# A change to a kernel

A Trainium2 kernel in raw Bass. Each change is traced through the code before it is run; then its result is given, and at the end why.

## The inputs

From the reference program:

~~~python
D_MODEL = 1024
BATCH = 1
SEQ = 512
DEPTH = 2
N_MIXERS = 2
N_SGU_LAYERS = (DEPTH + 1) // 2
N_SWA_LAYERS = DEPTH // 2
CHUNK = 128
SGU_WIDTH = 2 * D_MODEL
SGU_GROUPS = 16
SGU_GROUP_DIM = SGU_WIDTH // SGU_GROUPS
HEAD_DIM = 64
N_HEADS = D_MODEL // HEAD_DIM
N_KV_HEADS = 4
KV_GROUP = N_HEADS // N_KV_HEADS
WINDOW = 128
BLOCK = WINDOW
REL_BUCKETS = 32
REL_MAX_DIST = 128
D_FF = 2816
CONV_WIDTH = 3
EPS = 1e-6
kernel_name = "hybrid_sgu_swa_convffn"
_drawn_inputs = setup_inputs
def setup_inputs(seed: int = 0) -> dict:
    key = jax.random.key(seed)
    ks = jax.random.split(key, 20)
    f32 = jnp.float32
    nrm = lambda k, shape, scale: jax.random.normal(k, shape, f32) * scale
    return {
        "x": nrm(ks[0], (BATCH, SEQ, D_MODEL), 1.0),
        "mix_norm": 1.0 + nrm(ks[1], (DEPTH, D_MODEL), 0.05),
        "ffn_norm": 1.0 + nrm(ks[2], (DEPTH, D_MODEL), 0.05),
        "sgu_w_in": nrm(ks[3], (N_SGU_LAYERS, D_MODEL, 2 * SGU_WIDTH), D_MODEL ** -0.5),
        "sgu_v_gain": 1.0 + nrm(ks[4], (N_SGU_LAYERS, SGU_WIDTH), 0.05),
        "sgu_w_s": nrm(ks[5], (N_SGU_LAYERS, SGU_GROUPS, CHUNK, CHUNK), CHUNK ** -0.5),
        "sgu_b_s": 1.0 + nrm(ks[6], (N_SGU_LAYERS, SGU_GROUPS, CHUNK), 0.05),
        "sgu_w_out": nrm(ks[7], (N_SGU_LAYERS, SGU_WIDTH, D_MODEL), SGU_WIDTH ** -0.5),
        "attn_w_qkv": nrm(ks[8], (N_SWA_LAYERS, D_MODEL, (N_HEADS + 2 * N_KV_HEADS) * HEAD_DIM), D_MODEL ** -0.5),
        "attn_q_gain": 1.0 + nrm(ks[9], (N_SWA_LAYERS, HEAD_DIM), 0.05),
        "attn_k_gain": 1.0 + nrm(ks[10], (N_SWA_LAYERS, HEAD_DIM), 0.05),
        "attn_sinks": nrm(ks[11], (N_SWA_LAYERS, N_HEADS), 0.5),
        "attn_w_o": nrm(ks[12], (N_SWA_LAYERS, N_HEADS * HEAD_DIM, D_MODEL), (N_HEADS * HEAD_DIM) ** -0.5),
        "rel_bias": nrm(ks[13], (REL_BUCKETS, N_HEADS), 0.5),
        "ffn_w_up": nrm(ks[14], (DEPTH, D_MODEL, 2 * D_FF), D_MODEL ** -0.5),
        "ffn_conv_w": nrm(ks[15], (DEPTH, CONV_WIDTH, 2 * D_FF), CONV_WIDTH ** -0.5),
        "ffn_conv_b": nrm(ks[16], (DEPTH, 2 * D_FF), 0.02),
        "ffn_w_down": nrm(ks[17], (DEPTH, D_FF, D_MODEL), D_FF ** -0.5),
    }
def setup_inputs(seed=0):
    import zlib
    import numpy as np
    out = dict(_drawn_inputs(seed))
    spreads = {}
    factors = {'sgu_v_gain': 2.731,
     'attn_q_gain': 8.0,
     'attn_k_gain': 8.0,
     'attn_sinks': 64.0,
     'ffn_conv_b': 3.251}
    for name, (base, spread) in spreads.items():
        noise = np.random.default_rng([zlib.crc32(name.encode()), seed]).standard_normal(out[name].shape)
        drawn = base * np.exp(spread * noise) if base else spread * noise
        out[name] = __import__('jax').numpy.asarray(drawn.astype(out[name].dtype))
    for name, factor in factors.items():
        out[name] = (out[name] * factor).astype(out[name].dtype)
    return out
~~~

## The kernel

This version passes the check below. Parts that the changes do not touch are left out, as marked.

~~~python
import math
from contextlib import ExitStack
import numpy as np
import concourse.bass as bass
from concourse import mybir
F32 = mybir.dt.float32
F32R = mybir.dt.float32r
ALU = mybir.AluOpType
ACT = mybir.ActivationFunctionType
AX_X = mybir.AxisListType.X
P = 128
D_MODEL = 1024
SEQ = 512
KT = D_MODEL // P
TT = SEQ // P
GROUPS = 16
HEADS = 16
KV_HEADS = 4
HD = 64
D_FF = 2816
PAIRS = D_FF // P
BUCKETS = 32
MAX_DIST = 128
EPS = 1e-6
MASKED = -1e30
CHUNK = 1024
C_V = 0
C_U = C_V + 16
C_OUT = C_U + 16
C_UP0 = C_OUT + 2 * KT
C_DN0 = C_UP0 + 2 * PAIRS
C_KV = C_DN0 + 3 * KT
C_Q = C_KV + 4
C_WO = C_Q + KT
C_UP1 = C_WO + KT
C_DN1 = C_UP1 + 2 * PAIRS
CHUNKS = C_DN1 + 3 * KT
RING = 4
RAW = 2
AHEAD = 3
G_V, G_U, G_UP0, G_KV, G_UP1 = 0, 16, 32, 76, 80
A_S, A_OUT, A_DN0, A_WO, A_DN1 = 0, 16, 24, 32, 40
MISC = 7
B_S, B_T, B_O, B_Q = 0, 2, 4, 6
PC_MIX, PC_FFN, PC_VG, PC_CONV = 0, 2 * KT, 4 * KT, 4 * KT + GROUPS
PC_ALL = PC_CONV + 2 * 2 * PAIRS * 4
PR_QG, PR_KG, PR_SINK, PR_ALL = 0, HD, 2 * HD, 2 * HD + HEADS
SLOT_Q, SLOT_K, SLOT_V, SLOT_P = 0, 8, 10, 13
P_RING = 4
S_RING = 3
UNITS = KT * TT
Q_EARLY = 2
STEPS = 4 * (KT - Q_EARLY) + 16
LAG_T, LAG_PV, LAG_O = 2, 4, 6
def rolled(eng, n, body):
    body(0, True, n == 1)
    if n > 3:
        with eng.Fori(1, n - 1) as i:
            body(i, False, False)
    else:
        for i in range(1, n - 1):
            body(i, False, False)
    if n > 1:
        body(n - 1, False, True)
def build(nc, x_t, stream, cols, rows, ws_t, b_s, rel, onehot, masked, out_t):
    ctx = ExitStack()
    with ctx:
        def sb(name, shape, dt=F32):
            return ctx.enter_context(nc.sbuf_tensor(name, shape, dt))
        def sem(name):
            return ctx.enter_context(nc.semaphore(name))
        ps = ctx.enter_context(nc.psum_tensor("ps", [P, 8, 512], F32))
        h = sb("h", [P, KT, SEQ])
        hn_h = sb("hn_h", [P, KT, SEQ], F32R)
        hn_l = sb("hn_l", [P, KT, SEQ], F32R)
        act_h = sb("act_h", [P, PAIRS, SEQ], F32R)
        act_l = sb("act_l", [P, PAIRS, SEQ], F32R)
        raw = sb("raw", [P, RAW, CHUNK])
        w_h = sb("w_h", [P, RING, CHUNK], F32R)
        w_l = sb("w_l", [P, RING, CHUNK], F32R)
# ... lines 81 to 97 left out
        r_q = sb("r_q", [P, 64])
        soft = sb("soft", [P, 6, 2 * UNITS])
# ... lines 100 to 113 left out
        at_s = work[:, 4096:5632].rearrange("p (r x n) -> p r x n", r=S_RING, x=2)
        kv = work[:, 0:2048].rearrange("p (t n) -> p t n", t=TT)
        kv_sq = work[:, 2048:2560].rearrange("p (r n) -> p r n", r=2)
        q_sq = r_row
# ... lines 118 to 121 left out
        v_h = act_h[:, SLOT_V:SLOT_V + 3, :].rearrange("p s n -> p (s n)")
        v_l = act_l[:, SLOT_V:SLOT_V + 3, :].rearrange("p s n -> p (s n)")
        def v_parts(v, t):
            return v[:, t * 384:(t + 1) * 384].rearrange("p (c z d) -> p c z d", c=2, z=3)[:, :, 0:3:2, :]
        def v_zeros(v):
            return v.rearrange("p (m z d) -> p m z d", m=2 * TT, z=3)[:, :, 1, :]
        lines = nc.dram_tensor("rel_lines", (HEADS, P, 384), F32, kind="Internal").ap()
# ... lines 129 to 138 left out
        hi_split = sem("hi_split")
        lo_split = sem("lo_split")
        chunk_used = sem("chunk_used")
        main_free = sem("main_free")
# ... lines 143 to 145 left out
        halves_ready = sem("halves_ready")
# ... lines 147 to 155 left out
        mean_ready = sem("mean_ready")
        r_ready = sem("r_ready")
# ... lines 158 to 182 left out
        prod_hi = sem("prod_hi")
        prod_lo = sem("prod_lo")
        kv_full = sem("kv_full")
        v_padded = sem("v_padded")
        vv_hi = sem("vv_hi")
        vv_lo = sem("vv_lo")
        k_squared = sem("k_squared")
# ... lines 190 to 195 left out
        kt_hi = sem("kt_hi")
        kt_lo = sem("kt_lo")
        q_hi = sem("q_hi")
        q_squared = sem("q_squared")
        q_free = sem("q_free")
# ... lines 201 to 205 left out
        q_scaled = sem("q_scaled")
# ... lines 207 to 210 left out
        s_biased = sem("s_biased")
# ... lines 212 to 217 left out
        rden = sem("rden")
        p_scaled = sem("p_scaled")
        p_turned = sem("p_turned")
        p_hi = sem("p_hi")
        p_lo = sem("p_lo")
        o_full = sem("o_full")
        o_hi = sem("o_hi")
        o_lo = sem("o_lo")
        block = ctx.enter_context(nc.Block())
        def operand_blocks(kb):
            return slice(kb * P, (kb + 1) * P)
        def q_bank(j):
            return 1 if j == 1 else B_Q
        def filler_chunk(u):
            if u % 4 or u >= STEPS:
                return None
            return C_Q + Q_EARLY + u // 4 if u // 4 < KT - Q_EARLY else C_WO + u // 4 - (KT - Q_EARLY)
        def settle(eng):
            eng.wait_ge(params_landed, 16)
        @block.sync
        def _(sp):
            def load(c, slot, again):
                if again:
                    sp.wait_ge(lo_split, c - RAW + 1)
                sp.dma_start(raw[:, slot, :], stream[c]).then_inc(raw_landed[slot], 16)
            sp.dma_start(colp[:], cols).then_inc(params_landed, 16)
            for d in range(KT):
                sp.dma_start(h[:, d, :], x_t[d]).then_inc(x_landed[d], 16)
                if d % 2 == 1 and d < 2 * RAW:
                    load(d // 2, d // 2, False)
            sp.dma_start(rowp[:], rows.partition_broadcast(P)).then_inc(rows_landed, 16)
            with sp.Fori(1, CHUNKS // RAW) as i:
                for k in range(RAW):
                    load(RAW * i + k, k, True)
            for d in range(KT):
                sp.wait_ge(out_free, A_DN1 + d + 1)
                sp.dma_start(out_t[d], h[:, d, :]).then_inc(out_stored, 16)
            sp.wait_ge(out_stored, 16 * KT)
        @block.gpsimd
        def _(pool):
# ... lines 258 to 267 left out
            def root(n_sem, n, dst, width, done):
                pool.wait_ge(n_sem, n)
                pool.tensor_tensor(dst, mean[:, 0:width], half_neg[:, 0:width], ALU.pow)\
                    .then_inc(done, 1)
# ... lines 272 to 278 left out
            def mask(g, s, turn):
                pool.wait_ge(ws_landed[s], 16 * (turn + 1))
                settle(pool)
                pool.affine_select(out=ring_w[:, s, :], in_=ring_w[:, s, :], compare_op=ALU.is_ge, fill=0.0,
                                   base=0, pattern=[[1, P]], channel_multiplier=-1).then_inc(ws_masked, 1)
# ... lines 284 to 294 left out
                    mask(4 * i + s, s, i)
            root(mean_ready, 2, r_col[:], TT, r_ready)
            root(mean_ready, 3, r_col[:], TT, r_ready)
            root(k_mean, 1, r_k[:], TT * KV_HEADS, rk_ready)
            for j in range(KT):
                part = slice(8 * j, 8 * j + 8)
                pool.wait_ge(q_mean, j + 1)
                pool.tensor_tensor(r_q[:, part], mean[:, part], half_neg[:, part], ALU.pow).then_inc(q_pow, 1)
            root(mean_ready, 4, r_col[:], TT, r_ready)
        @block.scalar
        def _(act):
            def tick(c, slot):
                if isinstance(c, int) and c + AHEAD >= CHUNKS:
                    return
                split(c + AHEAD, (slot + AHEAD) % RING, True)
# ... lines 310 to 322 left out
            def project(n, base, a_base, chunks, gain_col):
                per = {3: 4, 2: 2, 1: 4}[chunks]
                def body(i, first, last):
                    for dd in range(per):
                        d = i * per + dd
                        for k in range(chunks):
                            tick(base + (i * per + dd) * chunks + k, (dd * chunks + k) % RING)
                        if n < 4:
                            spread_hi(n, d, colp[:, gain_col + d:gain_col + d + 1] if isinstance(d, int)
                                      else colp[:, bass.ds(gain_col + d, 1)], out_free, a_base + d + 1,
                                      first and dd == 0)
                rolled(act, KT // per, body)
# ... lines 335 to 421 left out
            project(2, C_DN0, A_DN0, 3, PC_MIX + KT)
            for q in range(4):
                tick(C_KV + q, q)
            act.wait_ge(v_padded, 2)
            for t in range(TT):
                act.wait_ge(main_free, G_KV + t + 1)
                act.activation(v_parts(v_h, t), kv[:, t, 256:512].rearrange("p (c x d) -> p c x d", c=2, x=2),
# ... lines 429 to 431 left out
                act.activation(kv_sq[:, t % 2, :], kv[:, t, 0:256], ACT.Square).then_inc(k_squared, 1)
            def q_part(j):
                act.wait_ge(chunk_used, C_Q + j + 1)
                act.activation(act_h[:, SLOT_Q + j, :], ps[:, q_bank(j), :], ACT.Copy).then_inc(q_hi, 1)
                if j >= 1:
                    act.wait_ge(q_summed, j)
                act.activation(q_sq[:], ps[:, q_bank(j), :], ACT.Square).then_inc(q_squared, 1)
            def load_bias(c):
                heads = slice(8 * c, 8 * c + 8)
                act.dma_start(at_bias[:, heads, :],
                              bass.AP(lines.tensor, P - 1 + c * 8 * P * 384, [[383, P], [P * 384, 8], [1, 256]]))\
                    .then_inc(bias_landed[c], 16)
            tick(C_Q, 0)
            q_part(0)
            tick(C_Q + 1, 1)
            act.wait_ge(lines_stored, 16)
            act.wait_ge(vv_lo, TT)
            act.wait_ge(k_normed, TT)
            load_bias(0)
            q_part(1)
            for c in range(2):
                act.wait_ge(k_turned, 4 * c + 4)
                act.activation(act_h[:, SLOT_K + c, :], ps[:, B_O + c, :], ACT.Copy).then_inc(kt_hi, 1)
            load_bias(1)
            def attend(u):
                if filler_chunk(u) is not None:
                    tick(filler_chunk(u), filler_chunk(u) % RING)
                if u % 4 == 0 and 1 <= u // 4 < KT - Q_EARLY + 1:
                    q_part(u // 4 + Q_EARLY - 1)
                if u < UNITS:
                    first_key = P if u % TT == 0 else 0
                    act.wait_ge(sink_off, u + 1)
                    for x in range(2):
                        s = at_s[:, u % S_RING, x, first_key:]
                        act.activation(s, s, ACT.Exp, bias=soft[:, 0, 2 * u + x:2 * u + x + 1],
                                       accum_out=soft[:, 2, 2 * u + x:2 * u + x + 1]).then_inc(p_exp, 1)
                    act.activation(soft[:, 3, 2 * u:2 * u + 2], soft[:, 1, 2 * u:2 * u + 2], ACT.Exp)\
                        .then_inc(sink_exp, 1)
                if LAG_T <= u < UNITS + LAG_T:
                    w = u - LAG_T
                    first_half = 256 if w % TT == 0 else 0
                    act.wait_ge(p_turned, w + 1)
                    if w >= P_RING:
                        act.wait_ge(o_full, w - P_RING + 1)
                    act.activation(act_h[:, SLOT_P + w % P_RING, first_half:], ps[:, B_T + w % 2, first_half:],
                                   ACT.Copy).then_inc(p_hi, 1)
                w = u - LAG_O + 1
                if w % TT == TT - 1 and 0 <= w < UNITS:
                    act.wait_ge(o_full, w + 1)
                    act.activation(act_h[:, w // TT, :], ps[:, B_O + w // TT % 2, :], ACT.Copy).then_inc(o_hi, 1)
            for u in range(STEPS):
                attend(u)
            for j in range(KT // 2):
# ... lines 485 to 490 left out
        def _(dve):
            def tick(c, slot):
                if isinstance(c, int) and c + AHEAD >= CHUNKS:
                    return
                split(c + AHEAD, (slot + AHEAD) % RING)
# ... lines 496 to 511 left out
            def spread_lo(n, d, gain, first):
                gain_lo(n, d, gain)
                add_squares(n, d, first)
            def finish_norm(n, c, row):
                tick(c, 0)
                dve.wait_ge(col_summed, n + 1)
                dve.tensor_scalar(mean[:, 0:TT], ps[:, MISC, 0:TT], 1.0 / D_MODEL, EPS, ALU.mult, ALU.add)\
                    .then_inc(mean_ready, 1)
                dve.wait_ge(r_ready, n + 1)
                if row is None:
                    return
                dve.tensor_tensor(diag, ident[:].unsqueeze(1).broadcast_to([P, TT, P]),
                                  r_col[:].unsqueeze(2).broadcast_to([P, TT, P]), ALU.mult)\
                    .then_inc(diag_ready, 1)
                tick(c + 1, 1)
                dve.wait_ge(row_spread, row + 1)
                dve.tensor_copy(r_row[:], ps[:, MISC, :]).then_inc(row_ready, 1)
                dve.wait_ge(row_ready, row + 1)
            def project(n, base, a_base, chunks, gain_col):
                per = {3: 4, 2: 2, 1: 4}[chunks]
                def body(i, first, last):
                    for dd in range(per):
                        d = i * per + dd
                        for k in range(chunks):
                            tick(base + (i * per + dd) * chunks + k, (dd * chunks + k) % RING)
                        dve.wait_ge(chunk_used, base + (d + 1) * chunks)
                        dve.tensor_tensor(h[:, d, :], ps[:, 4 + dd % 2, :], h[:, d, :], ALU.add)\
                            .then_inc(out_free, 1)
                        if n < 4:
                            dve.wait_ge(out_free, a_base + d + 1)
                            spread_lo(n, d, colp[:, bass.ds(gain_col + d, 1)], first and dd == 0)
                rolled(dve, KT // per, body)
# ... lines 544 to 685 left out
            finish_norm(2, C_KV, None)
            dve.tensor_tensor(r2_col[:], r_col[:], r_col[:], ALU.mult).then_inc(rx_ready, 1)
            dve.tensor_scalar(r8_col[:], r_col[:], HD ** -0.5, None, ALU.mult).then_inc(rx_ready, 1)
            dve.memset(v_zeros(v_h).bitcast(F32), 0.0).then_inc(v_padded, 1)
            dve.memset(v_zeros(v_l).bitcast(F32), 0.0).then_inc(v_padded, 1)
            for q in range(1, 4):
                tick(C_KV + q, q)
            for t in range(TT):
# ... lines 694 to 720 left out
                                  ALU.mult).then_inc(k_normed, 1)
            def q_lo(j):
                dve.wait_ge(q_squared, j + 1)
                dve.tensor_tensor(act_l[:, SLOT_Q + j, :], ps[:, q_bank(j), :],
                                  act_h[:, SLOT_Q + j, :].bitcast(F32), ALU.subtract).then_inc(q_free, 1)
            def q_means(j):
                part = slice(8 * j, 8 * j + 8)
                two = lambda x: x.rearrange("p (t x) -> p t x", t=TT)
                dve.wait_ge(q_summed, j + 1)
                dve.wait_ge(rx_ready, 2)
                dve.tensor_tensor(two(r_q[:, part]), two(ps[:, MISC, part]),
                                  r2_col[:].unsqueeze(2).broadcast_to([P, TT, 2]), ALU.mult).then_inc(q_scaled, 1)
                dve.wait_ge(q_scaled, j + 1)
                dve.tensor_scalar(mean[:, part], r_q[:, part], 1.0 / HD, EPS, ALU.mult, ALU.add)\
                    .then_inc(q_mean, 1)
            def q_factors(j):
                part = slice(8 * j, 8 * j + 8)
                two = lambda x: x.rearrange("p (t x) -> p t x", t=TT)
                dve.wait_ge(q_pow, j + 1)
                dve.tensor_tensor(two(r_q[:, part]), two(r_q[:, part]),
                                  r8_col[:].unsqueeze(2).broadcast_to([P, TT, 2]), ALU.mult).then_inc(rq_ready, 1)
            q_lo(0)
            tick(C_Q + 1, 1)
            q_means(0)
            q_lo(1)
            for c in range(2):
                dve.wait_ge(kt_hi, c + 1)
                dve.tensor_tensor(act_l[:, SLOT_K + c, :], ps[:, B_O + c, :],
                                  act_h[:, SLOT_K + c, :].bitcast(F32), ALU.subtract).then_inc(kt_lo, 1)
            q_factors(0)
            q_means(1)
            q_factors(1)
            def attend(u):
                if filler_chunk(u) is not None:
                    tick(filler_chunk(u), filler_chunk(u) % RING)
                late = u - 4 * (KT - Q_EARLY) - 1
                if late >= 0 and late % 2 == 1:
                    d = late // 2
                    if d % 2:
# ... lines 760 to 762 left out
                    dve.tensor_tensor(h[:, d, :], ps[:, B_Q + d % 2, :], h[:, d, :], ALU.add)\
                        .then_inc(wo_added, 1)
                if u < UNITS:
                    j, n = u // TT, u % TT
                    first_key = P if n == 0 else 0
                    if n == 0:
                        dve.wait_ge(rq_ready, j + 1)
# ... lines 770 to 773 left out
                    col = 8 * j + 2 * n
                    for x in range(2):
                        dve.scalar_tensor_tensor(out=at_s[:, u % S_RING, x, first_key:],
                                                 in0=ps[:, B_S + x, first_key:256],
                                                 scalar=r_q[:, col + x:col + x + 1],
                                                 in1=at_bias[:, 2 * j + x, first_key:],
                                                 op0=ALU.mult, op1=ALU.add).then_inc(s_biased, 1)
# ... lines 781 to 798 left out
                    dve.wait_ge(m_ready, u + 1)
                    dve.tensor_tensor(soft[:, 1, two], soft[:, 0, two],
                                      rowp[:, PR_SINK + 2 * j:PR_SINK + 2 * j + 2], ALU.add).then_inc(sink_off, 1)
                if 1 <= u < UNITS + 1:
                    first_key = P if w % TT == 0 else 0
                    dve.wait_ge(rden, w + 1)
                    for x in range(2):
                        s = at_s[:, w % S_RING, x, first_key:]
                        dve.tensor_scalar(s, s, soft[:, 5, 2 * w + x:2 * w + x + 1], None, ALU.mult)\
                            .then_inc(p_scaled, 1)
                if u % 4 == 0 and 1 <= u // 4 < KT - Q_EARLY + 1:
                    q_lo(u // 4 + Q_EARLY - 1)
                if u % 4 == 1 and 1 <= u // 4 < KT - Q_EARLY + 1:
                    q_means(u // 4 + Q_EARLY - 1)
                if u % 4 == 2 and 1 <= u // 4 < KT - Q_EARLY + 1:
                    q_factors(u // 4 + Q_EARLY - 1)
                w = u - LAG_T - 1
                if 0 <= w < UNITS:
                    first_half = 256 if w % TT == 0 else 0
                    dve.wait_ge(p_hi, w + 1)
                    dve.tensor_tensor(act_l[:, SLOT_P + w % P_RING, first_half:], ps[:, B_T + w % 2, first_half:],
                                      act_h[:, SLOT_P + w % P_RING, first_half:].bitcast(F32), ALU.subtract)\
                        .then_inc(p_lo, 1)
                w = u - LAG_O
                if w % TT == TT - 1 and 0 <= w < UNITS:
                    j = w // TT
                    dve.wait_ge(o_hi, j + 1)
                    dve.tensor_tensor(act_l[:, j, :], ps[:, B_O + j % 2, :], act_h[:, j, :].bitcast(F32),
                                      ALU.subtract).then_inc(o_lo, 1)
            for u in range(STEPS + 1):
                attend(u)
            for j in range(KT // 2):
                tick(C_WO + 4 + j, j)
                dve.wait_ge(wo_added, KT)
                for d in (2 * j, 2 * j + 1):
# ... lines 834 to 843 left out
        def _(pe):
            def mm3(dst, stat_h, stat_l, mov_h, mov_l, start, stop):
                pe.matmul(dst, stat_h, mov_h, start=start, stop=False)
                pe.matmul(dst, stat_h, mov_l, start=False, stop=False)
                return pe.matmul(dst, stat_l, mov_h, start=False, stop=stop)
            def norm_sums(n):
                pe.wait_ge(sq_added, KT * (n + 1))
                for t in range(TT):
                    m = pe.matmul(ps[:, MISC, t:t + 1], sq_sum[:, t * P:(t + 1) * P], ones[:, 0:1],
                                  start=True, stop=True)
                m.then_inc(col_summed, 1)
# ... lines 855 to 885 left out
            def project(base, a_base, chunks, tiles, slot0, ready, r_base, per_tile):
                per = {3: 4, 2: 2, 1: 4}[chunks]
                def body(i, first, last):
                    for dd in range(per):
                        d = i * per + dd
                        a = a_base + d
                        pe.wait_ge(out_free, a - 1)
                        for part in range(chunks):
                            c = base + (i * per + dd) * chunks + part
                            slot = (dd * chunks + part) % RING
                            pe.wait_ge(lo_split, c + 1)
                            for k in range(8 * part, min(8 * part + 8, tiles)):
                                if first and dd == 0:
                                    pe.wait_ge(ready, r_base + per_tile * (k + 1))
                                b = operand_blocks(k % 8)
                                m = mm3(ps[:, 4 + dd % 2, :], w_h[:, slot, b], w_l[:, slot, b],
                                        act_h[:, slot0 + k, :], act_l[:, slot0 + k, :],
                                        k == 0, k == tiles - 1)
                            m.then_inc(chunk_used, 1)
                rolled(pe, KT // per, body)
            def ffn_up(n, base, g_base):
                def body(i, first, last):
                    for k in range(4):
                        pe.wait_ge(main_free, g_base + 4 * i + k - 3)
                        tile_chunk(base + 4 * i + k, k, k, n, first and k == 0)
                        if first and k == 0:
                            norm_sums(n)
                        if first and k == 1:
                            norm_row((n + 1) // 2)
                rolled(pe, PAIRS // 2, body)
# ... lines 916 to 954 left out
                    norm_sums(2)
            def q_sums(j):
                pe.wait_ge(q_squared, j + 1)
                pe.wait_ge(q_scaled, j) if j >= 1 else pe.wait_ge(halves_ready, 3)
                for t in range(TT):
                    m = pe.matmul(ps[:, MISC, j * 8 + 2 * t:j * 8 + 2 * t + 2], q_sq[:, t * P:(t + 1) * P],
                                  halves[:], start=True, stop=True)
                m.then_inc(q_summed, 1)
            def q_quarter(j, q):
                c = C_Q + j
                if q == 0:
                    pe.wait_ge(lo_split, c + 1)
                    if j == 1:
                        pe.wait_ge(main_free, G_KV + 2)
                    elif j >= 2:
                        pe.wait_ge(q_free, j)
                for k in (2 * q, 2 * q + 1):
                    b = operand_blocks(k)
                    m = mm3(ps[:, q_bank(j), :], w_h[:, c % RING, b], w_l[:, c % RING, b], hn_h[:, k, :],
                            hn_l[:, k, :], k == 0, k == KT - 1)
                if q == 3:
                    m.then_inc(chunk_used, 1)
            def wo_quarter(w):
                c, d = C_WO + w // 4, w // 2
                if w == 0:
                    pe.wait_ge(o_lo, 4)
                    pe.wait_ge(q_free, KT)
                if w == 2:
                    pe.wait_ge(q_scaled, KT)
                if w % 4 == 0:
                    pe.wait_ge(lo_split, c + 1)
                if w % 2 == 0 and d >= 2:
                    pe.wait_ge(wo_added, d - 1)
                for k in (2 * (w % 2), 2 * (w % 2) + 1):
                    b = operand_blocks(4 * (d % 2) + k)
                    m = mm3(ps[:, B_Q + d % 2, :], w_h[:, c % RING, b], w_l[:, c % RING, b], act_h[:, k, :],
                            act_l[:, k, :], k == 0, k == 3)
                if w % 2 == 1:
                    m.then_inc(chunk_used if d % 2 else wo_half, 1)
            def turn_k(c):
                for t in range(TT):
                    pe.wait_ge(k_normed, t + 1)
                    pe.transpose(ps[:, B_O + c, t * P:(t + 1) * P], k_n[:, t, c * P:(c + 1) * P], ident[:])\
                        .then_inc(k_turned, 1)
            for q in range(4):
                q_quarter(0, q)
            for q in range(4):
                q_quarter(1, q)
                if q == 0:
                    q_sums(0)
            pe.wait_ge(out_free, A_DN0 + KT)
            turn_k(0)
            turn_k(1)
            q_sums(1)
            def attend(u):
                if u % 4 == 1 and 1 <= u // 4 < KT - Q_EARLY + 1:
                    q_sums(u // 4 + Q_EARLY - 1)
                w = u - LAG_T
                if 0 <= w < UNITS:
                    pe.wait_ge(p_scaled, 2 * w + 2)
                    if w >= 2:
                        pe.wait_ge(p_lo, w - 1)
                    for half in range(1 if w % TT == 0 else 0, 2):
                        for x in range(2):
                            m = pe.transpose(ps[:, B_T + w % 2, (2 * half + x) * P:(2 * half + x + 1) * P],
                                             at_s[:, w % S_RING, x, half * P:(half + 1) * P], ident[:])
                    m.then_inc(p_turned, 1)
                if u < UNITS:
                    j, n = u // TT, u % TT
                    if u == 0:
                        pe.wait_ge(kt_lo, 2)
                        pe.wait_ge(q_free, 2)
                    elif n == 0:
                        pe.wait_ge(q_free, j + 1)
                    if u >= 1:
                        pe.wait_ge(s_biased, 2 * u)
                    first_key = P if n == 0 else 0
                    keys = slice((n - 1) * P + first_key, (n + 1) * P)
                    q = slice(n * P, (n + 1) * P)
                    for x in range(2):
                        part = slice(x * HD, (x + 1) * HD)
                        m = mm3(ps[:, B_S + x, first_key:256], act_h[part, j, q], act_l[part, j, q],
                                act_h[part, SLOT_K + j // 4, keys], act_l[part, SLOT_K + j // 4, keys], True, True)
                    m.then_inc(s_full, 1)
                w = u - LAG_PV
                if 0 <= w < UNITS:
                    j, n = w // TT, w % TT
                    pe.wait_ge(p_lo, w + 1)
                    if w == 0:
                        pe.wait_ge(vv_lo, TT)
                    if n == 0 and j >= 2:
                        pe.wait_ge(o_lo, j - 1)
                    terms = [(half, x) for half in ([1] if n == 0 else [0, 1]) for x in range(2)]
                    for half, x in terms:
                        v = (n - 1 + half) * 384 + j // 4 * 192 + x * HD
                        pt = slice(half * 256 + x * P, half * 256 + (x + 1) * P)
                        m = mm3(ps[:, B_O + j % 2, n * P:(n + 1) * P], v_h[:, v:v + P], v_l[:, v:v + P],
                                act_h[:, SLOT_P + w % P_RING, pt], act_l[:, SLOT_P + w % P_RING, pt],
                                (half, x) == terms[0], (half, x) == terms[-1])
                    m.then_inc(o_full, 1)
                f = u - 4 * (KT - Q_EARLY)
                if f < 0:
                    q_quarter(u // 4 + Q_EARLY, u % 4)
                else:
                    wo_quarter(f)
            for u in range(STEPS):
                attend(u)
            for j in range(KT // 2):
# ... lines 1063 to 1089 left out
def kernel(**inputs):
# ... lines 1091 to 1102 left out
    def by_token(w):
        n = w.shape[1]
        return w.reshape(4, 2, P, n // 512, 512).transpose(3, 0, 2, 1, 4).reshape(-1, P, CHUNK)
    def by_halves(w):
        return w.reshape(2, 4, P, 4, 2, P).transpose(0, 3, 2, 4, 1, 5).reshape(-1, P, CHUNK)
# ... lines 1108 to 1141 left out
    args = [nc.dram_tensor(k, v.shape, F32, kind="ExternalInput").ap() for k, v in arrays.items()]
    args.append(nc.dram_tensor("out_t", (KT, P, SEQ), F32, kind="ExternalOutput").ap())
# ... lines 1144 to 1147 left out
~~~

## The check

Each version is built for the chip and then run in the instruction-level simulator with its race detector on. The run must end, and the outputs must be finite and agree with the reference within bounds. A version can fail by a data race, a semaphore race, a deadlock, NaN or inf, wrong values, a read of memory that it has not written, or a refusal by the build. The simulator fills memory that was never written with NaN and refuses most reads of bytes that still belong to an earlier tile.

## Change 1, to the kernel above

~~~diff
--- before.py
+++ after.py
@@ -45,13 +45,14 @@
 PC_MIX, PC_FFN, PC_VG, PC_CONV = 0, 2 * KT, 4 * KT, 4 * KT + GROUPS
 PC_ALL = PC_CONV + 2 * 2 * PAIRS * 4
 PR_QG, PR_KG, PR_SINK, PR_ALL = 0, HD, 2 * HD, 2 * HD + HEADS
-SLOT_Q, SLOT_K, SLOT_V, SLOT_P = 0, 8, 10, 13
+SLOT_Q, SLOT_K, SLOT_V, SLOT_P = 0, 8, 12, 15
 P_RING = 4
 S_RING = 3
 UNITS = KT * TT
-Q_EARLY = 2
-STEPS = 4 * (KT - Q_EARLY) + 16
-LAG_T, LAG_PV, LAG_O = 2, 4, 6
+Q_EARLY = 3
+WO_STEP = 24
+STEPS = WO_STEP + 16
+LAG_T, LAG_PV, LAG_O = 3, 5, 6
 def rolled(eng, n, body):
     body(0, True, n == 1)
     if n > 3:
@@ -183,7 +184,7 @@
         prod_hi = sem("prod_hi")
         prod_lo = sem("prod_lo")
         kv_full = sem("kv_full")
-        v_padded = sem("v_padded")
+        padded = sem("padded")
         vv_hi = sem("vv_hi")
         vv_lo = sem("vv_lo")
         k_squared = sem("k_squared")
@@ -226,12 +227,17 @@
         block = ctx.enter_context(nc.Block())
         def operand_blocks(kb):
             return slice(kb * P, (kb + 1) * P)
-        def q_bank(j):
-            return 1 if j == 1 else B_Q
         def filler_chunk(u):
-            if u % 4 or u >= STEPS:
+            if u % 4 or u >= STEPS or 4 * (KT - Q_EARLY) <= u < WO_STEP:
                 return None
-            return C_Q + Q_EARLY + u // 4 if u // 4 < KT - Q_EARLY else C_WO + u // 4 - (KT - Q_EARLY)
+            return C_Q + Q_EARLY + u // 4 if u < WO_STEP else C_WO + (u - WO_STEP) // 4
+        def unit(u):
+            return 2 * (u // 8) + u % 2, 2 * (u // 4 % 2) + u % 4 // 2
+        def quad(x, q):
+            n = q % 2 * 2 * P
+            return x[:, 2 * (q // 2):2 * (q // 2) + 2, n:n + 2 * P].rearrange("p i (n q) -> p i n q", n=2)
+        def quad_bank(q):
+            return ps[:, B_O + q % 2, :].rearrange("p (n i q) -> p i n q", n=2, i=2)
         def settle(eng):
             eng.wait_ge(params_landed, 16)
         @block.sync
@@ -295,11 +301,37 @@
                     mask(4 * i + s, s, i)
             root(mean_ready, 2, r_col[:], TT, r_ready)
             root(mean_ready, 3, r_col[:], TT, r_ready)
+            pool.wait_ge(chunk_used, C_KV)
+            pool.wait_ge(r_ready, 3)
+            pads = [act[rows_, SLOT_K + x:SLOT_K + 4:2, :] for act in (act_h, act_l)
+                    for x, rows_ in ((0, slice(HD, P)), (1, slice(0, HD)))]
+            for i, part in enumerate([*pads, v_zeros(v_h), v_zeros(v_l)]):
+                pool.memset(part.bitcast(F32), 0.0).then_inc(padded, 1)
+                pool.wait_ge(padded, i + 1)
             root(k_mean, 1, r_k[:], TT * KV_HEADS, rk_ready)
-            for j in range(KT):
+            def q_root(j):
                 part = slice(8 * j, 8 * j + 8)
                 pool.wait_ge(q_mean, j + 1)
                 pool.tensor_tensor(r_q[:, part], mean[:, part], half_neg[:, part], ALU.pow).then_inc(q_pow, 1)
+            q_root(0)
+            q_root(1)
+            pool.wait_ge(lo_split, C_Q + Q_EARLY + AHEAD)
+            for u in range(STEPS):
+                if u % 4 == 2 and u // 4 + 2 < KT:
+                    q_root(u // 4 + 2)
+                if 1 <= u < UNITS + 1:
+                    w = u - 1
+                    first_key = P if unit(w)[1] == 0 else 0
+                    pool.wait_ge(rden, w + 1)
+                    for x in range(2):
+                        part = at_s[:, w % S_RING, x, first_key:]
+                        pool.tensor_scalar(part, part, soft[:, 5, 2 * w + x:2 * w + x + 1], 1.0, ALU.mult,
+                                           ALU.mult).then_inc(p_scaled, 1)
+                if filler_chunk(u) is not None:
+                    c = filler_chunk(u) + AHEAD
+                    pool.wait_ge(hi_split, c + 1)
+                    pool.tensor_tensor(w_l[:, c % RING, :], raw[:, c % RAW, :], w_h[:, c % RING, :].bitcast(F32),
+                                       ALU.subtract).then_inc(lo_split, 1)
             root(mean_ready, 4, r_col[:], TT, r_ready)
         @block.scalar
         def _(act):
@@ -422,7 +454,7 @@
             project(2, C_DN0, A_DN0, 3, PC_MIX + KT)
             for q in range(4):
                 tick(C_KV + q, q)
-            act.wait_ge(v_padded, 2)
+            act.wait_ge(padded, 6)
             for t in range(TT):
                 act.wait_ge(main_free, G_KV + t + 1)
                 act.activation(v_parts(v_h, t), kv[:, t, 256:512].rearrange("p (c x d) -> p c x d", c=2, x=2),
@@ -432,10 +464,10 @@
                 act.activation(kv_sq[:, t % 2, :], kv[:, t, 0:256], ACT.Square).then_inc(k_squared, 1)
             def q_part(j):
                 act.wait_ge(chunk_used, C_Q + j + 1)
-                act.activation(act_h[:, SLOT_Q + j, :], ps[:, q_bank(j), :], ACT.Copy).then_inc(q_hi, 1)
+                act.activation(act_h[:, SLOT_Q + j, :], ps[:, B_Q + j % 2, :], ACT.Copy).then_inc(q_hi, 1)
                 if j >= 1:
                     act.wait_ge(q_summed, j)
-                act.activation(q_sq[:], ps[:, q_bank(j), :], ACT.Square).then_inc(q_squared, 1)
+                act.activation(q_sq[:], ps[:, B_Q + j % 2, :], ACT.Square).then_inc(q_squared, 1)
             def load_bias(c):
                 heads = slice(8 * c, 8 * c + 8)
                 act.dma_start(at_bias[:, heads, :],
@@ -444,22 +476,34 @@
             tick(C_Q, 0)
             q_part(0)
             tick(C_Q + 1, 1)
+            q_part(1)
             act.wait_ge(lines_stored, 16)
             act.wait_ge(vv_lo, TT)
             act.wait_ge(k_normed, TT)
             load_bias(0)
-            q_part(1)
             for c in range(2):
                 act.wait_ge(k_turned, 4 * c + 4)
-                act.activation(act_h[:, SLOT_K + c, :], ps[:, B_O + c, :], ACT.Copy).then_inc(kt_hi, 1)
+                for x in range(2):
+                    part = slice(x * HD, (x + 1) * HD)
+                    act.activation(act_h[part, SLOT_K + 2 * c + x, :], ps[part, B_O + c, :], ACT.Copy)\
+                        .then_inc(kt_hi, 1)
             load_bias(1)
+            tick(C_Q + 2, 2)
             def attend(u):
                 if filler_chunk(u) is not None:
                     tick(filler_chunk(u), filler_chunk(u) % RING)
-                if u % 4 == 0 and 1 <= u // 4 < KT - Q_EARLY + 1:
-                    q_part(u // 4 + Q_EARLY - 1)
+                if u % 4 == 0 and u // 4 + 2 < KT:
+                    q_part(u // 4 + 2)
+                w = u - LAG_T
+                if 0 <= w < UNITS:
+                    first_half = 256 if unit(w)[1] == 0 else 0
+                    act.wait_ge(p_turned, w + 1)
+                    if w >= P_RING:
+                        act.wait_ge(o_full, (w - P_RING) // 2 + 1)
+                    act.activation(act_h[:, SLOT_P + w % P_RING, first_half:], ps[:, B_T + w % 2, first_half:],
+                                   ACT.Copy).then_inc(p_hi, 1)
                 if u < UNITS:
-                    first_key = P if u % TT == 0 else 0
+                    first_key = P if unit(u)[1] == 0 else 0
                     act.wait_ge(sink_off, u + 1)
                     for x in range(2):
                         s = at_s[:, u % S_RING, x, first_key:]
@@ -467,18 +511,10 @@
                                        accum_out=soft[:, 2, 2 * u + x:2 * u + x + 1]).then_inc(p_exp, 1)
                     act.activation(soft[:, 3, 2 * u:2 * u + 2], soft[:, 1, 2 * u:2 * u + 2], ACT.Exp)\
                         .then_inc(sink_exp, 1)
-                if LAG_T <= u < UNITS + LAG_T:
-                    w = u - LAG_T
-                    first_half = 256 if w % TT == 0 else 0
-                    act.wait_ge(p_turned, w + 1)
-                    if w >= P_RING:
-                        act.wait_ge(o_full, w - P_RING + 1)
-                    act.activation(act_h[:, SLOT_P + w % P_RING, first_half:], ps[:, B_T + w % 2, first_half:],
-                                   ACT.Copy).then_inc(p_hi, 1)
-                w = u - LAG_O + 1
-                if w % TT == TT - 1 and 0 <= w < UNITS:
-                    act.wait_ge(o_full, w + 1)
-                    act.activation(act_h[:, w // TT, :], ps[:, B_O + w // TT % 2, :], ACT.Copy).then_inc(o_hi, 1)
+                w = u - LAG_O
+                if w % 4 == 3 and 0 <= w < UNITS:
+                    act.wait_ge(o_full, w // 2 + 1)
+                    act.activation(quad(act_h, w // 4), quad_bank(w // 4), ACT.Copy).then_inc(o_hi, 1)
             for u in range(STEPS):
                 attend(u)
             for j in range(KT // 2):
@@ -686,8 +722,6 @@
             finish_norm(2, C_KV, None)
             dve.tensor_tensor(r2_col[:], r_col[:], r_col[:], ALU.mult).then_inc(rx_ready, 1)
             dve.tensor_scalar(r8_col[:], r_col[:], HD ** -0.5, None, ALU.mult).then_inc(rx_ready, 1)
-            dve.memset(v_zeros(v_h).bitcast(F32), 0.0).then_inc(v_padded, 1)
-            dve.memset(v_zeros(v_l).bitcast(F32), 0.0).then_inc(v_padded, 1)
             for q in range(1, 4):
                 tick(C_KV + q, q)
             for t in range(TT):
@@ -721,14 +755,14 @@
                                   ALU.mult).then_inc(k_normed, 1)
             def q_lo(j):
                 dve.wait_ge(q_squared, j + 1)
-                dve.tensor_tensor(act_l[:, SLOT_Q + j, :], ps[:, q_bank(j), :],
+                dve.tensor_tensor(act_l[:, SLOT_Q + j, :], ps[:, B_Q + j % 2, :],
                                   act_h[:, SLOT_Q + j, :].bitcast(F32), ALU.subtract).then_inc(q_free, 1)
             def q_means(j):
                 part = slice(8 * j, 8 * j + 8)
                 two = lambda x: x.rearrange("p (t x) -> p t x", t=TT)
                 dve.wait_ge(q_summed, j + 1)
                 dve.wait_ge(rx_ready, 2)
-                dve.tensor_tensor(two(r_q[:, part]), two(ps[:, MISC, part]),
+                dve.tensor_tensor(two(r_q[:, part]), two(ps[:, B_Q + j % 2, 0:8]),
                                   r2_col[:].unsqueeze(2).broadcast_to([P, TT, 2]), ALU.mult).then_inc(q_scaled, 1)
                 dve.wait_ge(q_scaled, j + 1)
                 dve.tensor_scalar(mean[:, part], r_q[:, part], 1.0 / HD, EPS, ALU.mult, ALU.add)\
@@ -741,19 +775,21 @@
                                   r8_col[:].unsqueeze(2).broadcast_to([P, TT, 2]), ALU.mult).then_inc(rq_ready, 1)
             q_lo(0)
             tick(C_Q + 1, 1)
+            q_lo(1)
             q_means(0)
-            q_lo(1)
             for c in range(2):
-                dve.wait_ge(kt_hi, c + 1)
-                dve.tensor_tensor(act_l[:, SLOT_K + c, :], ps[:, B_O + c, :],
-                                  act_h[:, SLOT_K + c, :].bitcast(F32), ALU.subtract).then_inc(kt_lo, 1)
+                for x in range(2):
+                    part = slice(x * HD, (x + 1) * HD)
+                    dve.wait_ge(kt_hi, 2 * c + x + 1)
+                    dve.tensor_tensor(act_l[part, SLOT_K + 2 * c + x, :], ps[part, B_O + c, :],
+                                      act_h[part, SLOT_K + 2 * c + x, :].bitcast(F32), ALU.subtract)\
+                        .then_inc(kt_lo, 1)
             q_factors(0)
+            tick(C_Q + 2, 2)
             q_means(1)
             q_factors(1)
             def attend(u):
-                if filler_chunk(u) is not None:
-                    tick(filler_chunk(u), filler_chunk(u) % RING)
-                late = u - 4 * (KT - Q_EARLY) - 1
+                late = u - WO_STEP - 1
                 if late >= 0 and late % 2 == 1:
                     d = late // 2
                     if d % 2:
@@ -763,7 +799,7 @@
                     dve.tensor_tensor(h[:, d, :], ps[:, B_Q + d % 2, :], h[:, d, :], ALU.add)\
                         .then_inc(wo_added, 1)
                 if u < UNITS:
-                    j, n = u // TT, u % TT
+                    j, n = unit(u)
                     first_key = P if n == 0 else 0
                     if n == 0:
                         dve.wait_ge(rq_ready, j + 1)
@@ -774,7 +810,7 @@
                     col = 8 * j + 2 * n
                     for x in range(2):
                         dve.scalar_tensor_tensor(out=at_s[:, u % S_RING, x, first_key:],
-                                                 in0=ps[:, B_S + x, first_key:256],
+                                                 in0=ps[:, B_S + u % 2, x * 256 + first_key:(x + 1) * 256],
                                                  scalar=r_q[:, col + x:col + x + 1],
                                                  in1=at_bias[:, 2 * j + x, first_key:],
                                                  op0=ALU.mult, op1=ALU.add).then_inc(s_biased, 1)
@@ -799,34 +835,23 @@
                     dve.wait_ge(m_ready, u + 1)
                     dve.tensor_tensor(soft[:, 1, two], soft[:, 0, two],
                                       rowp[:, PR_SINK + 2 * j:PR_SINK + 2 * j + 2], ALU.add).then_inc(sink_off, 1)
-                if 1 <= u < UNITS + 1:
-                    first_key = P if w % TT == 0 else 0
-                    dve.wait_ge(rden, w + 1)
-                    for x in range(2):
-                        s = at_s[:, w % S_RING, x, first_key:]
-                        dve.tensor_scalar(s, s, soft[:, 5, 2 * w + x:2 * w + x + 1], None, ALU.mult)\
-                            .then_inc(p_scaled, 1)
-                if u % 4 == 0 and 1 <= u // 4 < KT - Q_EARLY + 1:
-                    q_lo(u // 4 + Q_EARLY - 1)
-                if u % 4 == 1 and 1 <= u // 4 < KT - Q_EARLY + 1:
-                    q_means(u // 4 + Q_EARLY - 1)
-                if u % 4 == 2 and 1 <= u // 4 < KT - Q_EARLY + 1:
-                    q_factors(u // 4 + Q_EARLY - 1)
-                w = u - LAG_T - 1
+                if u % 4 != 2 and u // 4 + 2 < KT:
+                    [q_lo, q_means, None, q_factors][u % 4](u // 4 + 2)
+                w = u - LAG_T
                 if 0 <= w < UNITS:
-                    first_half = 256 if w % TT == 0 else 0
+                    first_half = 256 if unit(w)[1] == 0 else 0
                     dve.wait_ge(p_hi, w + 1)
                     dve.tensor_tensor(act_l[:, SLOT_P + w % P_RING, first_half:], ps[:, B_T + w % 2, first_half:],
                                       act_h[:, SLOT_P + w % P_RING, first_half:].bitcast(F32), ALU.subtract)\
                         .then_inc(p_lo, 1)
                 w = u - LAG_O
-                if w % TT == TT - 1 and 0 <= w < UNITS:
-                    j = w // TT
-                    dve.wait_ge(o_hi, j + 1)
-                    dve.tensor_tensor(act_l[:, j, :], ps[:, B_O + j % 2, :], act_h[:, j, :].bitcast(F32),
+                if w % 4 == 3 and 0 <= w < UNITS:
+                    dve.wait_ge(o_hi, w // 4 + 1)
+                    dve.tensor_tensor(quad(act_l, w // 4), quad_bank(w // 4), quad(act_h, w // 4).bitcast(F32),
                                       ALU.subtract).then_inc(o_lo, 1)
             for u in range(STEPS + 1):
                 attend(u)
+            dve.wait_ge(lo_split, C_WO + 4 + AHEAD)
             for j in range(KT // 2):
                 tick(C_WO + 4 + j, j)
                 dve.wait_ge(wo_added, KT)
@@ -955,9 +980,9 @@
                     norm_sums(2)
             def q_sums(j):
                 pe.wait_ge(q_squared, j + 1)
-                pe.wait_ge(q_scaled, j) if j >= 1 else pe.wait_ge(halves_ready, 3)
+                pe.wait_ge(q_free, j + 1)
                 for t in range(TT):
-                    m = pe.matmul(ps[:, MISC, j * 8 + 2 * t:j * 8 + 2 * t + 2], q_sq[:, t * P:(t + 1) * P],
+                    m = pe.matmul(ps[:, B_Q + j % 2, 2 * t:2 * t + 2], q_sq[:, t * P:(t + 1) * P],
                                   halves[:], start=True, stop=True)
                 m.then_inc(q_summed, 1)
             def q_quarter(j, q):
@@ -965,12 +990,12 @@
                 if q == 0:
                     pe.wait_ge(lo_split, c + 1)
                     if j == 1:
-                        pe.wait_ge(main_free, G_KV + 2)
+                        pe.wait_ge(mean_ready, 3)
                     elif j >= 2:
-                        pe.wait_ge(q_free, j)
+                        pe.wait_ge(q_scaled, j - 1)
                 for k in (2 * q, 2 * q + 1):
                     b = operand_blocks(k)
-                    m = mm3(ps[:, q_bank(j), :], w_h[:, c % RING, b], w_l[:, c % RING, b], hn_h[:, k, :],
+                    m = mm3(ps[:, B_Q + j % 2, :], w_h[:, c % RING, b], w_l[:, c % RING, b], hn_h[:, k, :],
                             hn_l[:, k, :], k == 0, k == KT - 1)
                 if q == 3:
                     m.then_inc(chunk_used, 1)
@@ -978,8 +1003,6 @@
                 c, d = C_WO + w // 4, w // 2
                 if w == 0:
                     pe.wait_ge(o_lo, 4)
-                    pe.wait_ge(q_free, KT)
-                if w == 2:
                     pe.wait_ge(q_scaled, KT)
                 if w % 4 == 0:
                     pe.wait_ge(lo_split, c + 1)
@@ -996,67 +1019,69 @@
                     pe.wait_ge(k_normed, t + 1)
                     pe.transpose(ps[:, B_O + c, t * P:(t + 1) * P], k_n[:, t, c * P:(c + 1) * P], ident[:])\
                         .then_inc(k_turned, 1)
+            pe.wait_ge(halves_ready, 3)
             for q in range(4):
                 q_quarter(0, q)
             for q in range(4):
                 q_quarter(1, q)
-                if q == 0:
-                    q_sums(0)
+            q_sums(0)
             pe.wait_ge(out_free, A_DN0 + KT)
             turn_k(0)
             turn_k(1)
+            for q in range(4):
+                q_quarter(2, q)
             q_sums(1)
             def attend(u):
-                if u % 4 == 1 and 1 <= u // 4 < KT - Q_EARLY + 1:
-                    q_sums(u // 4 + Q_EARLY - 1)
+                if u % 4 == 1 and u // 4 + 2 < KT:
+                    q_sums(u // 4 + 2)
                 w = u - LAG_T
                 if 0 <= w < UNITS:
                     pe.wait_ge(p_scaled, 2 * w + 2)
                     if w >= 2:
                         pe.wait_ge(p_lo, w - 1)
-                    for half in range(1 if w % TT == 0 else 0, 2):
+                    for half in range(1 if unit(w)[1] == 0 else 0, 2):
                         for x in range(2):
                             m = pe.transpose(ps[:, B_T + w % 2, (2 * half + x) * P:(2 * half + x + 1) * P],
                                              at_s[:, w % S_RING, x, half * P:(half + 1) * P], ident[:])
                     m.then_inc(p_turned, 1)
                 if u < UNITS:
-                    j, n = u // TT, u % TT
+                    j, n = unit(u)
                     if u == 0:
-                        pe.wait_ge(kt_lo, 2)
-                        pe.wait_ge(q_free, 2)
-                    elif n == 0:
+                        pe.wait_ge(kt_lo, 4)
+                        pe.wait_ge(padded, 4)
+                    if n == 0:
                         pe.wait_ge(q_free, j + 1)
-                    if u >= 1:
-                        pe.wait_ge(s_biased, 2 * u)
+                    if u >= 2:
+                        pe.wait_ge(s_biased, 2 * u - 2)
                     first_key = P if n == 0 else 0
                     keys = slice((n - 1) * P + first_key, (n + 1) * P)
                     q = slice(n * P, (n + 1) * P)
                     for x in range(2):
-                        part = slice(x * HD, (x + 1) * HD)
-                        m = mm3(ps[:, B_S + x, first_key:256], act_h[part, j, q], act_l[part, j, q],
-                                act_h[part, SLOT_K + j // 4, keys], act_l[part, SLOT_K + j // 4, keys], True, True)
+                        k_slot = SLOT_K + 2 * (j // 4) + x
+                        m = mm3(ps[:, B_S + u % 2, x * 256 + first_key:(x + 1) * 256], act_h[:, j, q], act_l[:, j, q],
+                                act_h[:, k_slot, keys], act_l[:, k_slot, keys], True, True)
                     m.then_inc(s_full, 1)
                 w = u - LAG_PV
-                if 0 <= w < UNITS:
-                    j, n = w // TT, w % TT
+                if w % 2 == 1 and 0 <= w < UNITS:
+                    j, n = unit(w)
+                    if w % 4 == 1 and w >= 8:
+                        pe.wait_ge(o_lo, w // 4 - 1)
                     pe.wait_ge(p_lo, w + 1)
-                    if w == 0:
+                    if w == 1:
                         pe.wait_ge(vv_lo, TT)
-                    if n == 0 and j >= 2:
-                        pe.wait_ge(o_lo, j - 1)
+                    slot = SLOT_P + (w - 1) % P_RING
                     terms = [(half, x) for half in ([1] if n == 0 else [0, 1]) for x in range(2)]
                     for half, x in terms:
                         v = (n - 1 + half) * 384 + j // 4 * 192 + x * HD
                         pt = slice(half * 256 + x * P, half * 256 + (x + 1) * P)
-                        m = mm3(ps[:, B_O + j % 2, n * P:(n + 1) * P], v_h[:, v:v + P], v_l[:, v:v + P],
-                                act_h[:, SLOT_P + w % P_RING, pt], act_l[:, SLOT_P + w % P_RING, pt],
+                        m = mm3(ps[:, B_O + w // 4 % 2, n % 2 * 256:n % 2 * 256 + 256], v_h[:, v:v + P],
+                                v_l[:, v:v + P], act_h[:, slot:slot + 2, pt], act_l[:, slot:slot + 2, pt],
                                 (half, x) == terms[0], (half, x) == terms[-1])
                     m.then_inc(o_full, 1)
-                f = u - 4 * (KT - Q_EARLY)
-                if f < 0:
+                if u < 4 * (KT - Q_EARLY):
                     q_quarter(u // 4 + Q_EARLY, u % 4)
-                else:
-                    wo_quarter(f)
+                elif u >= WO_STEP:
+                    wo_quarter(u - WO_STEP)
             for u in range(STEPS):
                 attend(u)
             for j in range(KT // 2):
~~~

### Trace

1. Diff in order.
   - Constants: K slots 8-11, V 12-14, P 15-18; Q_EARLY 3, WO_STEP 24, STEPS 40, lags 3/5/6.
   - `v_padded` becomes `padded`. `q_bank` is dropped; q uses banks 6 and 7. New helpers: `unit`, `quad`, `quad_bank`; `filler_chunk` is rewritten.
   - Pool gains six memsets, the q roots, the P scaling and nine low splits.
   - Scalar: `q_part(1)` moves earlier, K copies go per half into four slots, `tick(C_Q + 2, 2)` is added, P copy precedes Exp, outputs are copied per quad.
   - Vector: memsets, scaling and filler ticks leave; q means read banks 6/7; scores are read from bank `u % 2`; a `lo_split` wait is added.
   - PE: q sums move into the q bank, waits change, score operands become full height, PV runs on pairs.

2. Slots. PAIRS is 22, so slot 18 fits. V needs 4*384 = 1536 columns, exactly three slots, 12-14. P begins at 15. Nothing overlaps.

3. Could the pads hit live FFN data? Pool waits `chunk_used, C_KV` = 116, so every down-projection chunk has been consumed. Pads cover rows 64-127 of slots 8 and 10, and rows 0-63 of slots 9 and 11, in both high and low parts. Scalar writes K into the complementary rows. PE waits `kt_lo, 4` and `padded, 4`, which are exactly the four K pads. The V zeros are memsets 5 and 6, and Scalar waits `padded, 6` before `vv_hi`. All rows read by the full-height matmul are written, and the opposite head is multiplied by zero.

4. Is the split sequence whole when it passes between engines? C_Q = 120, C_WO = 128. Vector's `tick(C_Q + 2, 2)` splits chunk 125, giving `lo_split` 126. Pool waits 120+3+3 = 126. Its trips at u=0,4,8,12,16 split 126-130; u=20 is skipped; u=24,28,32,36 split 131-134. Vector then waits 128+4+3 = 135, which is chunk 134 done, and continues at 135. Increments from the two engines never overlap. `split` is partly unseen; the printed Pool line waits for `hi_split`, c+1, in the same order. At u=16 slot 130%4=2 last held chunk 126, used by `q_quarter(6, 3)` at u=15. At u=24 slot 3 held 127, finished at u=19. These do not stall. The raw load of c waits `lo_split` c-1, so Pool has read the older chunk.

5. Bank 7 is also MISC. Can q 1 collide with norm 2? PE waits `mean_ready, 3`, which follows Vector's read of MISC for n=2, and no row is spread for it. For q 2 the wait is `q_scaled, 1`: the sums of q 0 were read from bank 6. `q_sums(j)` waits `q_squared` and `q_free` j+1, so both readers of the q values are done before columns 0:8 are overwritten. wo starts after `q_scaled, KT`. The PSUM rule about two engines in one bank and quadrant is met.

6. Does the prologue lock? PE: q 0, q 1, `q_sums(0)`. The last needs `q_lo(0)`, which Vector runs before `q_lo(1)`. Scalar's `q_part(1)` needs `q_summed, 1`, available then. Vector proceeds to `q_means(0)`, PE turns K and runs q 2 after `q_scaled, 1`, then `q_sums(1)`. Vector's `tick(C_Q + 2)` needs Scalar's tick after the K copies; these need only `k_turned`, already issued by PE. No cycle. `halves_ready` is awaited a little earlier; its producer is left out, so its place cannot be checked.

7. Units: u=0..7 gives (0,0),(1,0),(0,1),(1,1),(0,2),(1,2),(0,3),(1,3); u=8 gives (2,0), u=31 gives (7,3). q 2 gets its low part at u=0 and factors at u=3; q 3 at u=4 and 7, before u=9. q 7 ends at u=23, before u=25. `q_free` j+1 and `rq_ready` j+1 are both satisfiable.

8. Scores: bank u%2, halves of 256 columns. u=2 waits `s_biased, 2`, both reads of unit 0; u=31 waits 60, unit 29. Start flags on x=1 clear bits, not data, and x=0 is complete. Banks 0 and 1 first use follows `k_normed, 4` through the K transposes.

9. Does `at_s` with three slots survive LAG_T = 3? At u, PE transposes u-3 and then computes score u. Vector's slot wait is in left-out lines. The transpose of u-3 precedes score u on PE, and matmuls complete in program order, as the Trainium skill's TensorE page states. Pool scales unit w at u=w+1 after `rden, w+1`; the statistics need the Exp results, though that `rden` production is unseen. PE waits `p_scaled, 2w+2`. Pool's operands are all SBUF, so the scaling is legal there, and each core touches its own partitions.

10. Is the P ring protected for pairs? w=4 waits `o_full` 1, w=6 waits 2, w=31 waits 14 (pair 26,27). PV at odd w reads slots (w-1)%4 and the next: 0-1 or 2-3. `p_lo, w+1` covers both. Timing: pair (2,3) is issued at u=8 and Scalar wants its slots at u=9.

11. Output layout. PV puts [unit even, unit odd] in 256 columns at (n%2)*256: order n, head pair, query. `quad_bank` reads n i q as i n q and `quad` writes slots 2(q//2), +1, tokens (q%2)*256 onward. They agree. Quad 0 overwrites q values of units 0-3 only after `o_full, 2`, when their scores are done. Bank reuse: w=9 waits `o_lo, 1` and w=29 waits 6, quad 5, the previous owner of its bank. wo at u=24 waits `o_lo, 4`: quads 0-3, slots 0-3 with all tokens, produced at u=21. Total `o_lo` is again 8.

12. Cycle in steady state, u=13: `q_sums(5)` needs Scalar's and Vector's u=12 parts. Vector u=12 needs `s_full` 13 from PE u=12. Transpose 10 needs Pool u=11, which needs Vector u=11. Scalar's P copy for 10 precedes Exp, needing PE u=13's first part. Pool u=14 q root needs `q_means(5)` at u=13. Every edge points backward or to an earlier part of u. At the tail, `late` 15 falls at u=40, inside STEPS+1.

13. The riskiest new access is Pool's low split and P scaling between Scalar and PE; `hi_split`, c+1, `rden`, w+1 and the two hand-over waits at 126 and 135 close it. Left-out consumers and the multi-dimensional moving operand are the remaining uncertainty. The forecast is a pass.

Verdict before the run: it passes the check (chance of passing: 82 in 100).

### Result

The version passed the check.

## Why change 1 passed

A near version failed with a data race:

~~~text
RaceCondition: Serialization hazard (Pool instruction with Q7 core 4 writing SBUF partitions 64-79 then Pool instruction with Q7 core 0 writing SBUF partitions 64-79): the earlier instruction is Pool instruction #65 and engine Pool is only synchronized with Pool instructions through #64 when the current instruction issues; two Q7 cores both reading, or both writing, the same 16 SBUF partitions at the same time can corrupt data and hang the Pool engine (seen on trn2 hardware). Make the Pool engine wait for the earlier instruction's completion before it issues the current one.
Earlier instruction:
[cut]
~~~

From that version to this one:

~~~diff
--- before.py
+++ after.py
@@ -303,4 +303,5 @@
             root(mean_ready, 3, r_col[:], TT, r_ready)
             pool.wait_ge(chunk_used, C_KV)
+            pool.wait_ge(r_ready, 3)
             pads = [act[rows_, SLOT_K + x:SLOT_K + 4:2, :] for act in (act_h, act_l)
                     for x, rows_ in ((0, slice(HD, P)), (1, slice(0, HD)))]
~~~

The fragile place is the first Pool memset. `root(mean_ready, 3, r_col[:], TT, r_ready)` starts at partition 0, so core 4 writes partitions 64-79. The first pad has `slice(HD, P)`, so its operand starts at 64 and core 0 writes the same partitions 64-79. The message states the rule: two Q7 cores must not both write the same 16 partitions at once, so Pool must wait for the earlier completion. The GPSIMD page agrees that consecutive Pool instructions are no barrier between cores.

The versions differ only in `pool.wait_ge(r_ready, 3)`. Without it, `pool.wait_ge(chunk_used, C_KV)` waits on PE's chunk count, not on the root's completion. The message reports Pool synchronized only through #64 while #65 is outstanding; #65 is likely that third root and the current instruction the first pad. With the wait, the root's own increment, the third on `r_ready`, must arrive first.

The four K pads alternate between start 64 and start 0, the two V memsets start at 0, and `pool.wait_ge(padded, i + 1)` separates each memset from the next and the last from `root(k_mean, 1, ...)`. A version without those waits was not run. The earlier kernel's printed Pool code has no such partial-height write; its two V zero fills ran on Vector.

On a chip. No chip run of this version is shown, and a pass in the simulator leaves that open.

The trace in hindsight. The forecast was right, but no step reached the line the near version tests. Step 3 followed the pads through `chunk_used, C_KV`, `padded, 4` and `padded, 6`, and never mentioned `r_ready, 3` or the change of start partition. Step 9 said "each core touches its own partitions" only of the scaling, where the operands start at 0; it was not tested on the pads, of which the first and third start at 64. Step 1 is wrong to list the q roots among what Pool gains: the earlier kernel's Pool already ran them in `for j in range(KT):`, and the change only moves them into `q_root(j)` and spreads the calls over the steps. Recounted, no printed number is false. Steps 4, 6, 9 and 12 leaned partly on left-out lines: `split`, the producers of `halves_ready` and `rden`, Vector's slot wait and `s_full` wait. The result settles, for the simulator, step 13's doubt about left-out consumers and the multi-dimensional moving operand.

To carry over. When Pool instructions with different start partitions are added, recount which Q7 core serves each 16 partitions from each operand's start, and look for a wait on the preceding Pool instruction's own completion, at both ends of the new group.
